# A change to a kernel

A Trainium2 kernel in raw Bass. Each change is traced through the code before it is run; then its result is given, and at the end why.

## The inputs

From the reference program:

~~~python
D_MODEL = 1024
BATCH = 1
SEQ = 1024
DEPTH = 1
DEC_BATCH = 1
DEC_SEQ = 64
PAST_LEN = 2048
CHUNK = 64
D_MIX = D_MODEL
POOL_WIDTH = D_MIX // 2
POOL_WINDOWS = (2, 4, 8, 16)
N_POOL_GROUPS = len(POOL_WINDOWS)
POOL_GROUP_W = POOL_WIDTH // N_POOL_GROUPS
POOL_HIST = max(POOL_WINDOWS) - 1
HEAD_DIM = 64
N_HEADS = (D_MIX - POOL_WIDTH) // HEAD_DIM
N_KV_HEADS = 2
GQ = N_HEADS // N_KV_HEADS
ATTN_WIDTH = N_HEADS * HEAD_DIM
KV_WIDTH = N_KV_HEADS * HEAD_DIM
IN_WIDTH = POOL_WIDTH + ATTN_WIDTH + 2 * KV_WIDTH
WINDOW = 128
PREV_CHUNKS = WINDOW // CHUNK
N_EXPERTS = 64
TOP_K = 6
N_EXPERT_GROUPS = 8
TOPK_GROUPS = 4
D_EXPERT = 256
D_SHARED = 256
ROUTED_SCALE = 2.5
EXPERT_BLOCK = 128
NORM_EPS = 1e-6
kernel_name = 'streaming_pool_swa_sink_moe'
_drawn_inputs = setup_inputs
def setup_inputs(seed: int = 0) -> dict:
    key = jax.random.key(seed)
    ks = jax.random.split(key, 24)
    def nrm(k, shape, scale):
        return jax.random.normal(k, shape, jnp.float32) * scale
    kv_rows = min(WINDOW, PAST_LEN)
    return {
        'x_prompt': nrm(ks[0], (BATCH, SEQ, D_MODEL), 1.0),
        'x_sample': nrm(ks[1], (DEC_BATCH, DEC_SEQ, D_MODEL), 1.0),
        'c_prompt': nrm(ks[2], (BATCH, D_MODEL), 1.0),
        'c_sample': nrm(ks[3], (DEC_BATCH, D_MODEL), 1.0),
        'state_pool': nrm(ks[4], (DEPTH, DEC_BATCH, POOL_HIST, POOL_WIDTH), 1.0),
        'cache_k': nrm(ks[5], (DEPTH, DEC_BATCH, kv_rows, N_KV_HEADS, HEAD_DIM), 1.0),
        'cache_v': nrm(ks[6], (DEPTH, DEC_BATCH, kv_rows, N_KV_HEADS, HEAD_DIM), 1.0),
        'w_ada': nrm(ks[7], (DEPTH, D_MODEL, 6 * D_MODEL), 0.5 * D_MODEL ** -0.5),
        'b_ada': nrm(ks[8], (DEPTH, 6 * D_MODEL), 0.02),
        'norm_gains': 1.0 + nrm(ks[9], (DEPTH, 4, D_MODEL), 0.05),
        'w_in': nrm(ks[10], (DEPTH, D_MODEL, IN_WIDTH), D_MODEL ** -0.5),
        'w_pool': nrm(ks[11], (DEPTH, N_POOL_GROUPS, POOL_GROUP_W, POOL_GROUP_W), POOL_GROUP_W ** -0.5),
        'pool_scale': 1.0 + nrm(ks[12], (DEPTH, POOL_WIDTH), 0.05),
        'attn_sinks': nrm(ks[13], (DEPTH, N_HEADS), 0.5),
        'w_out': nrm(ks[14], (DEPTH, D_MIX, D_MODEL), D_MIX ** -0.5),
        'w_router': nrm(ks[15], (DEPTH, D_MODEL, N_EXPERTS), D_MODEL ** -0.5),
        'router_bias': nrm(ks[16], (DEPTH, N_EXPERTS), 0.01),
        'w_gate': nrm(ks[17], (DEPTH, N_EXPERTS, D_MODEL, D_EXPERT), D_MODEL ** -0.5),
        'w_up': nrm(ks[18], (DEPTH, N_EXPERTS, D_MODEL, D_EXPERT), D_MODEL ** -0.5),
        'w_down': nrm(ks[19], (DEPTH, N_EXPERTS, D_EXPERT, D_MODEL), D_EXPERT ** -0.5),
        'ws_gate': nrm(ks[20], (DEPTH, D_MODEL, D_SHARED), D_MODEL ** -0.5),
        'ws_up': nrm(ks[21], (DEPTH, D_MODEL, D_SHARED), D_MODEL ** -0.5),
        'ws_down': nrm(ks[22], (DEPTH, D_SHARED, D_MODEL), D_SHARED ** -0.5),
    }
def setup_inputs(seed=0):
    import zlib
    import numpy as np
    out = dict(_drawn_inputs(seed))
    spreads = {}
    factors = {'attn_sinks': 8.0}
    for name, (base, spread) in spreads.items():
        noise = np.random.default_rng([zlib.crc32(name.encode()), seed]).standard_normal(out[name].shape)
        drawn = base * np.exp(spread * noise) if base else spread * noise
        out[name] = __import__('jax').numpy.asarray(drawn.astype(out[name].dtype))
    for name, factor in factors.items():
        out[name] = (out[name] * factor).astype(out[name].dtype)
    return out
~~~

## The kernel

This version passes the check below. Parts that the changes do not touch are left out, as marked.

~~~python
from contextlib import ExitStack
import concourse.bass as bass
from concourse import mybir
F32 = mybir.dt.float32
F32R = mybir.dt.float32r
BF16 = mybir.dt.bfloat16
I32 = mybir.dt.int32
U32 = mybir.dt.uint32
ALU = mybir.AluOpType
ACT = mybir.ActivationFunctionType
AX = mybir.AxisListType
P = 128
D = 1024
KD = D // P
SEQ, DEC = 1024, 64
N = SEQ + DEC
NT = -(-N // P)
ROWS = [min(P, N - P * t) for t in range(NT)]
CHUNK = 64
PW = 512
WINDOWS = (2, 4, 8, 16)
NG = len(WINDOWS)
HIST = max(WINDOWS) - 1
HD = 64
NJ = 4
KV = 128
WIN = 128
INW = PW + 512 + 2 * KV
NE, TOPK, EG, TOPG = 64, 6, 8, 4
DE = 256
KF = DE // P
SCALE_R = 2.5
EPS = 1e-6
MAX_TILES = -(-(N * TOPK + NE * P) // P)
GROUPS, GROUP = 7, 8
AHEAD = 3
assert NE - 1 + GROUPS * GROUP >= MAX_TILES and GROUP % 2 == 0 and NE % 2 == 0
TAB = NE + GROUPS * GROUP + AHEAD
RING = 4
HIS = 2
SBUF_AT = 16512
PIECES = 4
WSLOT = KD * 2 * DE + KF * D
UL = HIST + SEQ + HIST + DEC
US = HIST + SEQ
KL = SEQ + WIN + DEC
BLOCKS = [(0, 512), (512, 512), (1024, DEC)]
CHUNKS = [(0, 0, 64, "v", -1), (64, 0, 128, "v", 0)]
# ... lines 49 to 51 left out
def build(nc, x_prompt, x_sample, c_prompt, c_sample, state_pool, cache_k, cache_v, w_ada, b_ada,
# ... lines 53 to 55 left out
    with ExitStack() as ctx:
        def sb(name, shape, dt=F32):
            return ctx.enter_context(nc.sbuf_tensor(name, shape, dt))
        def sem(name):
            return ctx.enter_context(nc.semaphore(name))
        h2_rows = nc.dram_tensor("h2_rows", (N, D), F32, kind="Internal").ap()
        x1_rows = nc.dram_tensor("x1_rows", (N, D), F32, kind="Internal").ap()
        y_acc = nc.dram_tensor("y_acc", (N + P, D), F32, kind="Internal").ap()
        BIG, TR, XS, RW = RING * WSLOT, KD * N, NT * D, 4 * 2 * D
# ... lines 65 to 69 left out
        def f32r_at(name, where, n):
            return nc.alloc_sbuf_tensor_at(name, [P, n], F32R, offset=SBUF_AT + 4 * where)
# ... lines 72 to 74 left out
        MAT = KD * DE
# ... lines 76 to 114 left out
        def tr_at(at, n):
            return tr[:, at:at + n]
        xg = [tr_at(0, D), tr_at(D, D)]
        yw = [tr_at(2 * D, D), tr_at(3 * D, D)]
        oh = tr_at(4 * D, NT * P // 2).bitcast(BF16).rearrange("p (t s) -> p t s", t=NT)
        sg = tr_at(5 * D, DE)
        act_m = tr_at(5 * D + DE, DE)
        def f32r_tiles(name, where, k):
            return f32r_at(name, where, k * P)[:, :].rearrange("p (k n) -> p k n", k=k)
        xTh, xTl = f32r_tiles("xTh", BIG + 6 * D, KD), f32r_tiles("xTl", BIG + 7 * D, KD)
        aTh, aTl = f32r_tiles("aTh", BIG + 8 * D, KF), f32r_tiles("aTl", BIG + 5 * D + 2 * DE, KF)
        def at(a, n):
            return big[:, a:a + n]
# ... lines 128 to 150 left out
        def g_buf(n):
            at_g[0] += n
            assert at_g[0] <= WSLOT - 2 * D
            return at(at_g[0] - n, n)
# ... lines 155 to 157 left out
        def x1_t(t):
            return at(WSLOT + D * t, D)
        def y_t(t):
            return at((3 * WSLOT + D * t) % BIG, D)
        def xf(t):
            return xs[:, WSLOT + D * (t % 3):WSLOT + D * (t % 3 + 1)]
# ... lines 164 to 168 left out
        def s_buf(n):
            at_s[0] += n
            assert at_s[0] <= NT * D
            return xs[:, at_s[0] - n:at_s[0]]
# ... lines 173 to 188 left out
        def h_buf(n):
            at_h[0] += n
            assert at_h[0] <= 3 * 2 * D
            return hb[:, at_h[0] - n:at_h[0]]
# ... lines 193 to 200 left out
        def small_g(n, k=NT):
            return g_buf(n * k).rearrange("p (t n) -> p t n", t=k)
# ... lines 203 to 208 left out
        ps = ctx.enter_context(nc.psum_tensor("ps", [P, 8, 512], F32))
        def bank(b):
            return ps[:, b, :]
        def pair(b):
            return ps[:, b:b + 2, :].rearrange("p b n -> p (b n)")
# ... lines 214 to 243 left out
        misc_ev = sem("misc_ev")
        uz_s = sem("uz_s")
        proj_mm = sem("proj_mm")
        ev_s = sem("ev_s")
# ... lines 248 to 286 left out
        xh_s = sem("xh_s")
        xl_s = sem("xl_s")
        ath_s = sem("ath_s")
        x1_st = [sem(f"x1_st{b}") for b in range(3)]
        shg_mm = sem("shg_mm")
        shs_s = sem("shs_s")
        sha_s = sem("sha_s")
        sht_mm = sem("sht_mm")
        sht_s = sem("sht_s")
        shd_mm = sem("shd_mm")
        shy_s = sem("shy_s")
        shy_st = [sem(f"shy_st{b}") for b in range(2)]
        maskb_s = sem("maskb_s")
        rank_mm = sem("rank_mm")
        tables = sem("tables")
        gu_slot = [sem(f"gu_slot{s}") for s in range(RING)]
        dn_slot = [sem(f"dn_slot{s}") for s in range(RING)]
        gu_ready = sem("gu_ready")
        dn_ready = sem("dn_ready")
        round_gu = sem("round_gu")
        round_d = sem("round_d")
        lo_gu = sem("lo_gu")
        lo_d = sem("lo_d")
# ... lines 310 to 332 left out
        def chained(eng, s):
            n = [0]
            def link(ins):
                n[0] += 1
                ins.then_inc(s, 1)
                eng.wait_ge(s, n[0])
            return link
        def rows_of(prompt, sample, t):
            return prompt[0, P * t:P * (t + 1), :] if t < SEQ // P else sample[0, :, :]
# ... lines 342 to 349 left out
        N_U = len(groups)
        for g in range(3):
            groups.append(("v", g, 0, 0))
        N_V = len(groups)
# ... lines 354 to 356 left out
        N_PROJ = len(groups)
# ... lines 358 to 360 left out
        VECS = [(2, 0, 1), (3, 2, None), (4, 1, 2), (5, 3, 3)]
        LAST_U = N_V + 10
        ROWS_AT = [6, N_U, N_V + 3, N_V + 9]
        def evac_group(eng, n, kind, c, a, n_):
            src = bank(n % 4)
            def copy(out, in_):
                return eng.activation(out, in_, ACT.Copy)
            if kind == "v":
                if c < 2:
                    return copy(vt[:, 4 * c:4 * c + 4, :], src.rearrange("p (t n) -> p t n", t=4))
                return copy(vt[0:DEC, 9, :], src[0:DEC, 0:KV])
            if kind == "pool":
                out, sc = hT[:, c, a:a + n_], colv[:, 96 + c:97 + c]
                return eng.activation(out, src[:, 0:n_], ACT.Copy, scale=sc)
            if c < NG:
                to = HIST + a if a < SEQ else US + HIST
# ... lines 377 to 381 left out
        NCH = len(CHUNKS)
        def raw_of(e, m):
            return raw[m][:, bass.ds(((e + 1) & (RING - 1)) * WSLOT, MAT)]
        def lo_of(e, m, n=1):
            return lor[:, bass.ds(((e + 1) & (RING - 1)) * WSLOT + m * MAT, n * MAT)]
        def hi_of(e, m, n=1):
            if m == 2:
                return hi_dn[:, bass.ds((e & (HIS - 1)) * WSLOT, MAT)]
            return hi_gu[:, bass.ds((e & (HIS - 1)) * WSLOT + m * MAT, n * MAT)]
        def split_rest(eng, e, m):
            return eng.tensor_tensor(lo_of(e, m), raw_of(e, m), hi_of(e, m).bitcast(F32), ALU.subtract)
        def raw_at(m, s):
            return raw[m][:, s * WSLOT:s * WSLOT + MAT]
        def sh_raw(m):
            return raw_at(m, 3)
        def sh_lo(m):
            return lor[:, 3 * WSLOT + m * MAT:3 * WSLOT + (m + 1) * MAT]
        def sh_hi(m):
            return hi_dn[:, 0:MAT] if m == 2 else hi_gu[:, m * MAT:(m + 1) * MAT]
        def tiles(eng, tile, last):
            with eng.Fori(0, NE // 2 - 1) as p:
                tile(p * 2 + 1, 1)
                tile(p * 2 + 2, 0)
            with eng.Fori(0, GROUPS) as g:
                with eng.If(g * GROUP + (NE - 1) <= last):
                    with eng.Fori(0, GROUP // 2) as p:
                        for odd in (1, 0):
                            i = g * GROUP + p * 2 + (NE - odd)
                            with eng.If(i <= last):
                                tile(i, odd)
        def last_tile(eng, last, step):
            for odd in range(2):
                with eng.If((last & 1) == odd):
                    step(last, odd)
        block = ctx.enter_context(nc.Block())
        @block.sync
        def _(sp):
# ... lines 419 to 457 left out
            def load_gate_up(g, s):
                for m, v in enumerate((gate_v, up_v)):
                    src = v.rearrange("(g s) p n -> s g p n", s=RING)[s, bass.ds(g, 1)].rearrange("a p n -> (a p) n")
                    sp.dma_start(raw_at(m, (s + 1) % RING), src).then_inc(gu_slot[s], 16)
            def load_down(g, s):
                src = down_v.rearrange("(g s) p k n -> s g p k n", s=RING)[s, bass.ds(g, 1)].rearrange("a p k n -> (a p) k n")
                sp.dma_start(raw_at(2, (s + 1) % RING).rearrange("p (k n) -> p k n", k=KF), src).then_inc(dn_slot[s], 16)
            def load_expert(g, s):
                load_gate_up(g, s)
                load_down(g, s)
# ... lines 468 to 477 left out
                if 1 <= t < NT - 2:
                    u_ = t + 2
                    sp.wait_ge(x1_st[u_ % 3], 16 * (u_ // 3))
                    sp.wait_ge(h2a_s, t)
                    sp.dma_start(xf(u_)[0:ROWS[u_], :], rows_of(x_prompt, x_sample, u_)).then_inc(x_in[u_], 16)
                sp.wait_ge(h2_s, t + 1)
                sp.dma_start(h2_rows[P * t:P * t + ROWS[t], :], h2p[t % 2][0:ROWS[t], :]).then_inc(h2_st[t % 2], 16)
            sp.wait_ge(mix_mm, NT)
            sp.wait_ge(h2t_mm, NT)
            sp.wait_ge(h2_st[0], 16 * ((NT + 1) // 2))
            sp.wait_ge(h2_st[1], 16 * (NT // 2))
            sp.wait_ge(h2_s, NT)
            load_expert(0, 0)
            load_expert(0, 1)
            for t in range(NT):
                sp.wait_ge(shy_s, t + 1)
                sp.dma_start(y_acc[P * t:P * t + ROWS[t], :], shy[t % 2][0:ROWS[t], :]).then_inc(shy_st[t % 2], 16)
            for b in range(2):
                sp.wait_ge(shy_st[b], 16 * ((NT + 1 - b) // 2))
            for s in range(2):
                sp.wait_ge(gu_slot[s], 32)
                sp.sem_inc(gu_ready, 1)
                sp.wait_ge(dn_slot[s], 16)
                sp.sem_inc(dn_ready, 1)
            sp.wait_ge(shd_mm, NT)
            sp.wait_ge(tables, 1)
            for b in range(2):
                sp.wait_ge(gathered[b], 16)
            load_expert(0, 2)
            load_expert(0, 3)
            sp.wait_ge(gu_slot[2], 32)
            sp.sem_inc(gu_ready, 1)
            sp.wait_ge(dn_slot[2], 16)
            sp.sem_inc(dn_ready, 1)
            sp.wait_ge(gu_slot[RING - 1], 32)
            sp.sem_inc(gu_ready, 1)
            with sp.Fori(1, NE // RING) as g:
                for s in range(RING):
                    last_of = sp.value_load(lasti[0:1, :].rearrange("a (g s) -> a s g", s=RING)[:, s, bass.ds(g - 1, 1)],
                                            min_val=0, max_val=MAX_TILES - 1)
                    sp.wait_ge(gu_mm, last_of + 1)
                    load_gate_up(g, s)
                    if s == 0:
                        sp.wait_ge(dn_slot[RING - 1], g * 16)
                    else:
                        sp.wait_ge(dn_slot[s - 1], g * 16 + 16)
                    sp.sem_inc(dn_ready, 1)
                    sp.wait_ge(dn_mm, last_of + 1)
                    load_down(g, s)
                    sp.wait_ge(gu_slot[s], g * 32 + 32)
                    sp.sem_inc(gu_ready, 1)
            sp.wait_ge(dn_slot[RING - 1], 16 * NE // RING)
            sp.sem_inc(dn_ready, 1)
            for t in range(NT):
                if D * t % WSLOT == 0:
# ... lines 533 to 546 left out
        def _(pool):
# ... lines 548 to 578 left out
            pool.wait_ge(ada_mm, 4)
            pool.memset(u[:, :, 0:HIST], 0.0).then_inc(uz_s, 1)
            pool.wait_ge(row_mm, 4)
            for b in range(2):
                ins = pool.memset(qbd[b], 0.0)
            ins.then_inc(uz_s, 1)
            pool.wait_ge(uz_s, 2)
            pool.wait_ge(ev_s, N_PROJ - 3)
            for n, (qc, _, _, _, _) in enumerate(CHUNKS):
# ... lines 588 to 593 left out
            def rest(out, of, hi):
                return pool.tensor_tensor(out, of, hi.bitcast(F32), ALU.subtract)
            def sh_x(t):
                r = slice(0, ROWS[t])
                pool.wait_ge(xh_s, t + 1)
                rest(Xl[t % 2][:, :, r], hT[:, :, P * t:P * t + ROWS[t]], Xh[t % 2][:, :, r]).then_inc(xl_s, 1)
            for t in range(NT):
                r, c = slice(0, ROWS[t]), t // (SEQ // P)
# ... lines 602 to 614 left out
                    pool.wait_ge(wsh_hi, 2)
                    pool.tensor_tensor(sh_lo(1), sh_raw(1), sh_hi(1).bitcast(F32), ALU.subtract).then_inc(wsh_lo, 1)
            def sh_act(t):
                r = slice(0, ROWS[t])
                pool.wait_ge(ath_s, t + 1)
                rest(aTsl[:, :, r], actTs[:, :, r], aTsh[:, :, r]).then_inc(sht_s, 1)
            sh_x(1)
            for t in range(NT):
                r = slice(0, ROWS[t])
                if t >= 1:
                    sh_act(t - 1)
                pool.wait_ge(shs_s, 2 * (t + 1))
                if t >= 1:
                    pool.wait_ge(sht_mm, t)
                pool.tensor_tensor(acts[r, :], sgs[r, :], ups[r, :], ALU.mult).then_inc(sha_s, 1)
                if t + 2 < NT:
                    sh_x(t + 2)
            sh_act(NT - 1)
            for b in range(2):
                pool.wait_ge(shy_st[b], 16 * ((NT + 1 - b) // 2))
            pool.wait_ge(added, 32)
            gather_bound, add_bound = pool.to_reg(N - 1), pool.to_reg(N + P - 1)
            def gather(i, b):
                pool.wait_ge(idx_s, i + 1)
                pool.sem_inc(pool_turn, 1)
                pool.indirect_dma_start(out=xg[b], out_offset=None, in_=h2_rows,
                                        in_offset=bass.IndirectOffsetOnAxis(ap=idxg[b][:, 0:1], axis=0),
                                        bounds_check=gather_bound, oob_is_err=False).then_inc(gathered[b], 16)
            def scatter_add(i, b):
                pool.wait_ge(added, 16 * (i + 2))
                pool.wait_ge(yw_s, i + 2)
                pool.sem_inc(pool_turn, 1)
                pool.indirect_dma_start(out=y_acc, out_offset=bass.IndirectOffsetOnAxis(ap=idxs[b][:, 0:1], axis=0),
                                        in_=yw[b], in_offset=None, bounds_check=add_bound,
                                        compute_op=ALU.add).then_inc(added, 16)
            def down_rest(e):
                pool.wait_ge(round_d, e + 1)
                split_rest(pool, e, 2).then_inc(lo_d, 1)
            pool.wait_ge(shd_mm, NT)
            for b in range(2):
                ins = pool.memset(xg[b], 0.0)
            ins.then_inc(uz_s, 1)
            pool.wait_ge(uz_s, 3)
            gather(0, 0)
            gather(1, 1)
            pool.wait_ge(xt_mm, 1)
            gather(2, 0)
            down_rest(0)
            pool.wait_ge(xt_mm, 2)
            gather(3, 1)
            pool.wait_ge(tables, 1)
            last = pool.value_load(lasti[0:1, NE - 1:NE], min_val=NE - 1, max_val=MAX_TILES - 1)
            def tile(i, odd):
                f = pool.value_load(ftab[0:1, bass.ds(i, 1)], min_val=0, max_val=2)
                e = pool.value_load(etab[0:1, bass.ds(i, 1)], min_val=0, max_val=NE - 1)
                with pool.If(f > 0):
                    down_rest(e)
                pool.wait_ge(xt_mm, i + 2)
                gather(i + AHEAD, 1 - odd)
                scatter_add(i - 1, 1 - odd)
# ... lines 675 to 681 left out
        def _(act):
# ... lines 683 to 687 left out
            for g in range(3):
# ... lines 689 to 700 left out
                for t in three:
                    r = slice(0, ROWS[t])
                    act.activation(xb[t % 6][r, :], xb[t % 6][r, :], ACT.Copy, scale=rstd[r, t:t + 1]).then_inc(xn_s, 1)
                if g == 0:
                    for b in range(4):
                        act.wait_ge(ada_mm, b + 1)
                        act.activation(mrow[:, 512 * b:512 * (b + 1)], bank(b)[0:2, :], ACT.Copy).then_inc(mrow_s, 1)
            for n, (kind, c, a, n_) in enumerate(groups):
                act.wait_ge(proj_mm, n + 1)
                evac_group(act, n, kind, c, a, n_).then_inc(ev_s, 1)
                if n == N_PROJ - 1:
                    act.wait_ge(outs_mm, 2)
                    act.wait_ge(row_s, 8)
                    act.activation(outst_p[:, 0, :], bank(4)[0:HIST, :], ACT.Copy)
                    act.activation(outst_p[:, 1, :], bank(5)[0:HIST, :], ACT.Copy)
                    act.activation(outst_k[:, 0, :], bank(6)[:, 0:KV], ACT.Copy)
                    act.activation(outst_k[0:DEC, 1, :], bank(6)[0:DEC, KV:2 * KV], ACT.Copy).then_inc(outs_ev, 1)
                    act.wait_ge(outs_ev, 1)
                    act.dma_start(pool_p[0, 0], outst_p[:, 0, :]).then_inc(outs_st, 16)
# ... lines 720 to 722 left out
            def exps(n):
                b, nk = n % 3, CHUNKS[n][2]
                act.wait_ge(mx_s, n + 1)
                if n >= 3:
                    act.wait_ge(pt_mm, n - 2)
                act.activation(small[:, b, 3, :], small[:, b, 2, :], ACT.Exp)
                for j in range(NJ):
                    src = ps[:, 2 * (n % 2) + j // 2, 192 * (j % 2):192 * (j % 2) + nk]
                    ins = act.activation(probs[b][:, j, 0:nk], src, ACT.Exp, bias=small[:, b, 1, j:j + 1],
                                         scale=HD ** -0.5, accum_out=small[:, b, 4, j:j + 1])
                ins.then_inc(ex_s, 1)
            def copy_pta(n):
                act.wait_ge(pt_mm, n + 1)
                if n >= 2:
                    act.wait_ge(pv_mm, n - 1)
                nk = CHUNKS[n][2]
                if nk >= 128:
                    act.activation(pta[n % 2], bank(4).rearrange("p (j n) -> p j n", j=NJ), ACT.Copy).then_inc(pta_s, 1)
                else:
                    act.sem_inc(pta_s, 1)
            for m in range(NCH + 2):
                if m < NCH:
# ... lines 745 to 747 left out
            def h2t_copy(t):
                act.wait_ge(h2t_mm, t + 1)
                act.activation(hT[:, :, P * t:P * t + ROWS[t]],
                               pair(4).rearrange("p (k n) -> p k n", k=KD)[:, :, 0:ROWS[t]], ACT.Copy).then_inc(h2t_s, 1)
            def round_x(t):
                r = slice(0, ROWS[t])
                act.wait_ge(h2t_s, t + 1)
                if t >= 2:
                    act.wait_ge(shg_mm, t - 1)
                act.activation(Xh[t % 2][:, :, r], hT[:, :, P * t:P * t + ROWS[t]], ACT.Copy).then_inc(xh_s, 1)
            for t in range(NT):
                r = slice(0, ROWS[t])
                if t == NT - 1:
                    round_x(0)
                act.wait_ge(mix_mm, t + 1)
                if t >= 1:
                    act.wait_ge(h2_s, t)
                act.activation(junkf[r, :], pair(2 * (t % 2))[r, :], ACT.Square, accum_out=ss1[r, t:t + 1]).then_inc(ssm_s, 1)
                if t >= 1:
                    h2t_copy(t - 1)
                if 3 <= t < 6:
                    act.wait_ge(wsh_s, 48)
                    act.activation(sh_hi(t - 3), sh_raw(t - 3), ACT.Copy).then_inc(wsh_hi, 1)
                act.wait_ge(msm_s, t + 1)
                act.activation(r1[r, t:t + 1], ss1[r, t:t + 1], ACT.Sqrt).then_inc(sqm_s, 1)
                act.wait_ge(x1_s, t + 1)
                act.activation(junkf[r, :], xf(t)[r, :], ACT.Square, accum_out=ss2[r, t:t + 1]).then_inc(ssx_s, 1)
                act.wait_ge(msx_s, t + 1)
                act.activation(r2[r, t:t + 1], ss2[r, t:t + 1], ACT.Sqrt).then_inc(sqx_s, 1)
            h2t_copy(NT - 1)
            def sh_silu(t):
                r = slice(0, ROWS[t])
                act.wait_ge(shg_mm, t + 1)
                if t >= 1:
                    act.wait_ge(sha_s, t)
                act.activation(sgs[r, :], bank(2)[r, 0:DE], ACT.Silu).then_inc(shs_s, 1)
                act.activation(ups[r, :], bank(2)[r, DE:2 * DE], ACT.Copy).then_inc(shs_s, 1)
            def sh_tail(t):
                r = slice(0, ROWS[t])
                act.wait_ge(shd_mm, t + 1)
                if t >= 2:
                    act.wait_ge(shy_st[t % 2], 16 * (t // 2))
                act.activation(shy[t % 2][r, :], pair(0)[r, :], ACT.Copy).then_inc(shy_s, 1)
            def at_copy(t):
                r = slice(0, ROWS[t])
                act.wait_ge(sht_mm, t + 1)
                src = bank(3)[:, 0:DE].rearrange("p (k n) -> p k n", k=KF)[:, :, r]
                act.activation(actTs[:, :, r], src, ACT.Copy)
                act.activation(aTsh[:, :, r], src, ACT.Copy).then_inc(ath_s, 1)
            sh_silu(0)
            for b in range(3):
                act.wait_ge(x1_st[b], 16 * 3)
            act.wait_ge(h2a_s, NT)
            round_x(1)
            act.wait_ge(log_mm, NT)
            act.wait_ge(misc_ev, 3)
            act.activation(score[:, 0:8, :], bank(6).rearrange("p (t e) -> p t e", e=NE), ACT.Sigmoid)
            act.activation(score[0:DEC, 8, :], bank(7)[0:DEC, 0:NE], ACT.Sigmoid).then_inc(score_s, 1)
            for t in range(NT):
                if t >= 1:
                    at_copy(t - 1)
                    sh_silu(t)
                if t + 2 < NT:
                    round_x(t + 2)
                if t >= 1:
                    sh_tail(t - 1)
            at_copy(NT - 1)
            sh_tail(NT - 1)
            def round_gate_up(e):
                act.wait_ge(gu_ready, e + 1)
                for m in range(2):
                    act.activation(hi_of(e, m), raw_of(e, m), ACT.Copy).then_inc(round_gu, 1)
            def round_down(e):
                act.wait_ge(dn_ready, e + 1)
                act.activation(hi_of(e, 2), raw_of(e, 2), ACT.Copy).then_inc(round_d, 1)
            def round_next(i):
                f = act.value_load(ftab[0:1, bass.ds(i + 1, 1)], min_val=0, max_val=2)
                e = act.value_load(etab[0:1, bass.ds(i + 1, 1)], min_val=0, max_val=NE - 1)
                with act.If(f > 1):
                    round_gate_up(e + 1)
            def xt_copy(i):
                act.wait_ge(xt_mm, i + 1)
                act.activation(xTh, pair(0).rearrange("p (k n) -> p k n", k=KD), ACT.Copy).then_inc(xt_s, 1)
            def silu_of(i):
                act.wait_ge(gu_mm, i + 1)
                act.activation(sg, bank(4)[:, 0:DE], ACT.Silu).then_inc(silu_s, 1)
            def at_copy(i):
                act.wait_ge(at_mm, i + 1)
                act.activation(aTh, bank(5)[:, 0:DE].rearrange("p (k n) -> p k n", k=KF), ACT.Copy).then_inc(at_s, 1)
            def y_of(i, b):
                act.wait_ge(slot_col, i + 1)
                act.wait_ge(dn_mm, i + 1)
                act.activation(yw[b], pair(2), ACT.Copy, scale=wcol[b][:, 0:1]).then_inc(yw_s, 1)
            act.wait_ge(tables, 1)
            act.wait_ge(shd_mm, NT)
            round_gate_up(0)
            xt_copy(0)
            round_gate_up(1)
            round_down(0)
            silu_of(0)
            xt_copy(1)
            round_next(0)
            last = act.value_load(lasti[0:1, NE - 1:NE], min_val=NE - 1, max_val=MAX_TILES - 1)
            def tile(i, odd):
                f = act.value_load(ftab[0:1, bass.ds(i, 1)], min_val=0, max_val=2)
                e = act.value_load(etab[0:1, bass.ds(i, 1)], min_val=0, max_val=NE - 1)
                at_copy(i - 1)
                with act.If(f > 0):
                    round_down(e)
                act.wait_ge(gu_mm, i + 1)
                act.wait_ge(act_s, i)
                act.activation(sg, bank(4)[:, 0:DE], ACT.Silu).then_inc(silu_s, 1)
                xt_copy(i + 1)
                round_next(i)
                y_of(i - 1, 1 - odd)
# ... lines 863 to 877 left out
        def _(dve):
# ... lines 879 to 887 left out
            def mean_eps(s):
                return dve.tensor_scalar(s, s, 1.0 / D, EPS, ALU.mult, ALU.add)
            def rms_of_three(g):
                dve.wait_ge(ss_s, g + 1)
                mean_eps(ss[:, 3 * g:3 * g + 3]).then_inc(ms_s, 1)
                dve.wait_ge(sq_s, g + 1)
                dve.reciprocal(rstd[:, 3 * g:3 * g + 3], rstd[:, 3 * g:3 * g + 3]).then_inc(rstd_s, 1)
# ... lines 895 to 917 left out
            def pooling():
                dve.wait_ge(ev_s, N_U)
                dve.wait_ge(outs_mm, 1)
                dve.wait_ge(uz_s, 1)
                for g, w in enumerate(WINDOWS):
                    cur, s = u[:, g, :], 1
# ... lines 924 to 934 left out
            for i, (_, kind, gain_row) in enumerate(VECS):
# ... lines 936 to 947 left out
                for c in range(2):
# ... lines 949 to 954 left out
                    else:
                        dve.sem_inc(row_s, 1)
            pooling()
            def maxima(n):
                b, nk = n % 3, CHUNKS[n][2]
                dve.wait_ge(sc_mm, n + 1)
                if n >= 3:
                    dve.wait_ge(pr_s, n - 2)
                s = ps[:, 2 * (n % 2):2 * (n % 2) + 2, 0:384].rearrange("p a (c n) -> p a c n", c=2)[:, :, :, 0:nk]
                v = small[:, b, :, :]
                link(dve.tensor_reduce(v[:, 0, :], s, AX.X, ALU.max))
                link(dve.scalar_tensor_tensor(v[:, 0, :], v[:, 0, :], HD ** -0.5, sink[:, :], ALU.mult, ALU.max))
                link(dve.tensor_scalar(v[:, 1, :], v[:, 0, :], -1.0, None, ALU.mult))
                dve.tensor_tensor(v[:, 2, :], sink[:, :], v[:, 1, :], ALU.add).then_inc(mx_s, 1)
            def normalise(n):
                b, nk = n % 3, CHUNKS[n][2]
                v = small[:, b, :, :]
                dve.wait_ge(ex_s, n + 1)
                link(dve.tensor_tensor(v[:, 5, :], v[:, 3, :], v[:, 4, :], ALU.add))
                link(dve.reciprocal(v[:, 6, :], v[:, 5, :]))
                dve.tensor_tensor(probs[b][:, :, 0:nk], probs[b][:, :, 0:nk],
                                  v[:, 6, :].unsqueeze(2).to_broadcast([P, NJ, nk]), ALU.mult).then_inc(pr_s, 1)
            def copy_ptb(n):
                dve.wait_ge(pt_mm, n + 1)
                if n >= 2:
                    dve.wait_ge(pv_mm, n - 1)
                if CHUNKS[n][2] % 128:
                    dve.tensor_copy(ptb[n % 2], bank(5)[0:64, :].rearrange("p (j n) -> p j n", j=NJ)).then_inc(ptb_s, 1)
                else:
                    dve.sem_inc(ptb_s, 1)
            def copy_o(n):
                dve.wait_ge(pv_mm, n + 1)
                qc = CHUNKS[n][0]
                dve.tensor_copy(hT[:, NG:NG + NJ, qc:qc + CHUNK],
                                bank(6 + n % 2)[:, 0:NJ * CHUNK].rearrange("p (j n) -> p j n", j=NJ)).then_inc(o_s, 1)
# ... lines 990 to 1082 left out
            link(dve.tensor_scalar(cnt, tend[:, :], float(P), None, ALU.mult))
            ef = score[0:1, 0:4, :].rearrange("p t e -> p (t e)")[:, 0:TAB]
            step = NT * NE * TOPK // NE
            for a in range(0, TAB, step):
                m = min(step, TAB - a)
                past = rtmp[0:1, :].bitcast(BF16)[:, 0:m * NE].rearrange("p (i e) -> p i e", e=NE)
                link(dve.tensor_tensor(past, cnt[0:1, :].unsqueeze(1).to_broadcast([1, m, NE]),
                                       base[0:1, a:a + m].unsqueeze(2).to_broadcast([1, m, NE]), ALU.is_le))
                link(dve.tensor_reduce(ef[:, a:a + m], past, AX.X, ALU.add))
            link(dve.tensor_scalar(ef, ef, float(NE - 1), None, ALU.min))
            first = rtmp[0:1, 0:TAB]
            link(dve.memset(first[:, 0:1], 1.0))
            link(dve.tensor_tensor(first[:, 1:TAB], ef[:, 1:TAB], ef[:, 0:TAB - 1], ALU.is_gt))
            link(dve.tensor_scalar(rtmp[0:1, TAB:2 * TAB], ef, float(NE - 1), 1.0, ALU.is_lt, ALU.add))
            dve.tensor_tensor(ftab[:, :], first, rtmp[0:1, TAB:2 * TAB], ALU.mult)
            dve.tensor_copy(etab[:, :], ef).then_inc(tables, 1)
            dve.wait_ge(tables, 1)
            dve.wait_ge(shd_mm, NT)
            def one_hot(i, e=None):
                if e is None:
                    e = dve.value_load(etab[0:1, bass.ds(i, 1)], min_val=0, max_val=NE - 1)
                dve.scalar_tensor_tensor(oh, pos[:, bass.ds(e, 1), :].rearrange("p a t -> p t a").to_broadcast([P, NT, P]),
                                         base[:, bass.ds(i, 1)], iota1[:, :].unsqueeze(1).to_broadcast([P, NT, P]),
                                         ALU.subtract, ALU.is_equal).then_inc(oh_s, 1)
            def slots(i, b, first=False):
                s = bank(6)
                if not first:
                    dve.wait_ge(gathered[b], 8 * (i - b))
                dve.wait_ge(slot_mm, i + 1)
                dve.tensor_reduce(sl[:, 0:1], s[:, 0:2], AX.X, ALU.add)
                dve.tensor_reduce(wtab[:, bass.ds(i, 1)], s[:, 2:5], AX.X, ALU.add).then_inc(dstep, 1)
                dve.wait_ge(dstep, 2 * i + 1)
                dve.tensor_scalar(sl[:, 1:2], sl[:, 0:1], 0.0, padcol[:, 0:1], ALU.is_equal, ALU.mult).then_inc(dstep, 1)
                dve.wait_ge(dstep, 2 * i + 2)
                dve.scalar_tensor_tensor(itab[:, bass.ds(i, 1)], sl[:, 0:1], -1.0, sl[:, 1:2], ALU.add, ALU.add)
                dve.scalar_tensor_tensor(idxg[b][:, 0:1], sl[:, 0:1], -1.0, sl[:, 1:2], ALU.add, ALU.add).then_inc(idx_s, 1)
            def act_of(i):
                dve.wait_ge(silu_s, i + 1)
                dve.tensor_tensor(act_m, sg, bank(4)[:, DE:2 * DE], ALU.mult).then_inc(act_s, 1)
            def mat_rest(e, m):
                dve.wait_ge(round_gu, 2 * e + m + 1)
                split_rest(dve, e, m).then_inc(lo_gu, 1)
            def gate_up_rest(e):
                for m in range(2):
                    mat_rest(e, m)
            def xt_rest(i):
                dve.wait_ge(xt_s, i + 1)
                dve.tensor_tensor(xTl, pair(0).rearrange("p (k n) -> p k n", k=KD), xTh.bitcast(F32), ALU.subtract)\
                    .then_inc(xtl_s, 1)
            def at_rest(i):
                dve.wait_ge(at_s, i + 1)
                dve.tensor_tensor(aTl, bank(5)[:, 0:DE].rearrange("p (k n) -> p k n", k=KF), aTh.bitcast(F32), ALU.subtract)\
                    .then_inc(atl_s, 1)
            def slot_columns(i, b):
                dve.tensor_copy(wcol[b][:, 0:1], wtab[:, bass.ds(i, 1)])
                dve.tensor_copy(idxs[b][:, 0:1], itab[:, bass.ds(i, 1)]).then_inc(slot_col, 1)
            dve.sem_inc(yw_s, 1)
            one_hot(0)
            slots(0, 0, first=True)
# ... lines 1142 to 1154 left out
            def rests(i):
                f = dve.value_load(ftab[0:1, bass.ds(i + 1, 1)], min_val=0, max_val=2)
                e = dve.value_load(etab[0:1, bass.ds(i + 1, 1)], min_val=0, max_val=NE - 1)
                with dve.If(f > 1):
                    mat_rest(e + 1, 0)
                at_rest(i)
                with dve.If(f > 1):
                    mat_rest(e + 1, 1)
            rests(0)
            def tile(i, odd):
                act_of(i)
                xt_rest(i + 1)
                e = dve.value_load(etab[0:1, bass.ds(i + AHEAD + 1, 1)], min_val=0, max_val=NE - 1)
                slots(i + AHEAD, 1 - odd)
                dve.wait_ge(added, 16 * i)
                slot_columns(i - 1, 1 - odd)
                one_hot(i + AHEAD + 1, e)
                rests(i)
# ... lines 1173 to 1189 left out
        def _(pe):
# ... lines 1191 to 1193 left out
            def transposes(t):
                r = slice(0, ROWS[t])
                pe.wait_ge(xn_s, t + 1)
                if t >= 2:
                    pe.wait_ge(ht_s, t - 1)
                for k in range(KD):
                    ins = pe.transpose(pair(2 * (t % 2))[:, P * k:P * k + ROWS[t]], xb[t % 6][r, P * k:P * (k + 1)],
                                       ident[r, r])
                ins.then_inc(ht_mm, 1)
# ... lines 1203 to 1219 left out
            def ada_rows(i):
                pe.wait_ge(acc_s, 2 * KD * (i + 1))
                if i >= 1:
                    pe.wait_ge(row_s, 2 * i)
                for c in range(2):
                    for half in range(2):
                        ins = pe.matmul(bank((6 if c == 0 else 4) + half), ones[:, :], acc[c][:, 512 * half:512 * (half + 1)],
                                        start=True, stop=True)
                ins.then_inc(row_mm, 1)
# ... lines 1229 to 1268 left out
            def scores(n):
                b, (qc, kc, nk, _, _) = n % 2, CHUNKS[n]
                pe.wait_ge(qbd_s, 2 * (n + 1))
                if n >= 2:
                    pe.wait_ge(ex_s, n - 1)
                for j in range(NJ):
                    ins = pe.matmul(ps[:, 2 * b + j // 2, 192 * (j % 2):192 * (j % 2) + nk], qbd[b][:, j, :],
                                    kT[:, kc:kc + nk], start=True, stop=True)
                ins.then_inc(sc_mm, 1)
            def prob_t(n):
                b, nk = n % 3, CHUNKS[n][2]
                pe.wait_ge(pr_s, n + 1)
                if n >= 1:
                    pe.wait_ge(pta_s, n)
                    pe.wait_ge(ptb_s, n)
                for j in range(NJ):
                    if nk >= 128:
                        ins = pe.transpose(bank(4)[:, P * j:P * (j + 1)], probs[b][:, j, 0:128], ident[:, :])
                    if nk % 128:
                        ins = pe.transpose(bank(5)[0:64, P * j:P * (j + 1)], probs[b][:, j, nk - 64:nk], ident[:, :])
                ins.then_inc(pt_mm, 1)
# ... lines 1290 to 1316 left out
            def mix(t):
                if t >= 2:
                    pe.wait_ge(res_s, t - 1)
                for half in range(2):
                    for k in range(KD):
                        ins = pe.matmul(bank(2 * (t % 2) + half)[0:ROWS[t], :], hT[:, k, P * t:P * t + ROWS[t]],
                                        wo[:, k, 512 * half:512 * half + 512], start=(k == 0), stop=(k == KD - 1))
                ins.then_inc(mix_mm, 1)
            def h2_t(t):
                r = slice(0, ROWS[t])
                pe.wait_ge(h2_s, t + 1)
                if t >= 1:
                    pe.wait_ge(h2t_s, t)
                for k in range(KD):
                    ins = pe.transpose(pair(4)[:, P * k:P * k + ROWS[t]], h2p[t % 2][r, P * k:P * (k + 1)], ident[r, r])
                ins.then_inc(h2t_mm, 1)
            def logits(t):
                pe.wait_ge(h2t_s, t + 1)
                out = bank(6 + t // 8)[0:ROWS[t], NE * (t % 8):NE * (t % 8 + 1)]
                for k in range(KD):
                    ins = pe.matmul(out, hT[:, k, P * t:P * t + ROWS[t]], wrt[:, k, :], start=(k == 0), stop=(k == KD - 1))
                ins.then_inc(log_mm, 1)
# ... lines 1339 to 1345 left out
            def passes(out, at_h, at_l, w_h, w_l, k, first, last):
                pe.matmul(out, at_h[:, k, :], w_h, start=first, stop=False)
                pe.matmul(out, at_h[:, k, :], w_l, start=False, stop=False)
                return pe.matmul(out, at_l[:, k, :], w_h, start=False, stop=last)
            def swiglu_in(b, xh, xl, wh, wl):
                gh, gl = [w.rearrange("p (m k n) -> p m k n", m=2, k=KD) for w in (wh, wl)]
                for k in range(KD):
                    ins = passes(bank(b), xh, xl, gh[:, :, k, :], gl[:, :, k, :], k, k == 0, k == KD - 1)
                return ins
            def swiglu_out(b, ah, al, wh, wl):
                for half in range(2):
                    c = slice(512 * half, 512 * half + 512)
                    dh, dl = [w.rearrange("p (k n) -> p k n", k=KF) for w in (wh, wl)]
                    for k in range(KF):
                        ins = passes(bank(b + half), ah, al, dh[:, k, c], dl[:, k, c], k, k == 0, k == KF - 1)
                return ins
            at_lo = 3 * WSLOT
            def sh_in(t):
                pe.wait_ge(xl_s, t + 1)
                if t >= 1:
                    pe.wait_ge(shs_s, 2 * t)
                swiglu_in(2, Xh[t % 2], Xl[t % 2], hi_gu[:, 0:2 * MAT], lor[:, at_lo:at_lo + 2 * MAT]).then_inc(shg_mm, 1)
            def sh_out(t):
                pe.wait_ge(sht_s, t + 1)
                if t >= 1:
                    pe.wait_ge(shy_s, t)
                swiglu_out(0, aTsh, aTsl, hi_dn[:, 0:MAT], lor[:, at_lo + 2 * MAT:at_lo + 3 * MAT]).then_inc(shd_mm, 1)
            def sh_t(t):
                r = slice(0, ROWS[t])
                pe.wait_ge(sha_s, t + 1)
                if t >= 1:
                    pe.wait_ge(shd_mm, t)
                for k in range(KF):
                    ins = pe.transpose(bank(3)[:, P * k:P * k + ROWS[t]], acts[r, P * k:P * (k + 1)], ident[r, r])
                ins.then_inc(sht_mm, 1)
# ... lines 1381 to 1383 left out
            h2_t(NT - 1)
            logits(NT - 1)
            pe.wait_ge(res_s, NT)
            for t in range(NT):
                if t >= 1:
                    sh_t(t - 1)
                    sh_in(t)
                if t >= 1:
                    sh_out(t - 1)
                if t == 4:
                    pe.wait_ge(maskb_s, 1)
                    for tt in range(NT + 1):
                        out = bank(6)[:, NE * tt:NE * (tt + 1)] if tt < 8 else bank(7)[:, NE * (tt - 8):NE * (tt - 7)]
                        for s in range(min(tt + 1, NT)):
                            ins = pe.matmul(out, (triub if s == tt else onesb)[:, :], maskb[:, s, :],
                                            start=(s == 0), stop=(s == min(tt, NT - 1)))
                    ins.then_inc(rank_mm, 1)
            sh_t(NT - 1)
            sh_out(NT - 1)
            def expert(i):
                return pe.value_load(etab[0:1, bass.ds(i, 1)], min_val=0, max_val=NE - 1)
            def slots(i, e=None, first=False):
                e = expert(i) if e is None else e
                if not first:
                    pe.wait_ge(idx_s, i)
                pe.wait_ge(oh_s, i + 1)
                for t in range(NT):
                    ins = pe.matmul(bank(6)[:, 0:5], oh[:, t, :], wp[:, t, bass.ds(e, 1), :].rearrange("p a c -> p (a c)"),
                                    start=(t == 0), stop=(t == NT - 1))
                ins.then_inc(slot_mm, 1)
            def x_t(i, b):
                pe.wait_ge(gathered[b], 8 * (i - b) + 16)
                for k in range(KD):
                    ins = pe.transpose(pair(0)[:, P * k:P * (k + 1)], xg[b][:, P * k:P * (k + 1)], ident[:, :])
                ins.then_inc(xt_mm, 1)
            def expert_in(i, e):
                pe.wait_ge(lo_gu, 2 * e + 2)
                pe.wait_ge(xtl_s, i + 1)
                swiglu_in(4, xTh, xTl, hi_of(e, 0, 2), lo_of(e, 0, 2)).then_inc(gu_mm, 1)
            def act_t(i):
                pe.wait_ge(act_s, i + 1)
                for k in range(KF):
                    ins = pe.transpose(bank(5)[:, P * k:P * (k + 1)], act_m[:, P * k:P * (k + 1)], ident[:, :])
                ins.then_inc(at_mm, 1)
            def expert_out(i, e):
                pe.wait_ge(yw_s, i + 1)
                pe.wait_ge(lo_d, e + 1)
                pe.wait_ge(atl_s, i + 1)
                swiglu_out(2, aTh, aTl, hi_of(e, 2), lo_of(e, 2)).then_inc(dn_mm, 1)
            pe.wait_ge(tables, 1)
            slots(0, first=True)
            slots(1)
            pe.wait_ge(shy_s, NT)
            x_t(0, 0)
            slots(2)
            expert_in(0, expert(0))
            x_t(1, 1)
            slots(3)
            last = pe.value_load(lasti[0:1, NE - 1:NE], min_val=NE - 1, max_val=MAX_TILES - 1)
            def tile(i, odd):
                e_out, e_in, e_next = expert(i - 1), expert(i), expert(i + AHEAD)
                act_t(i - 1)
                expert_in(i, e_in)
                x_t(i + 1, 1 - odd)
                slots(i + AHEAD, e_next)
                expert_out(i - 1, e_out)
            tiles(pe, tile, last)
            act_t(last)
            expert_out(last, expert(last))
_INS = ["x_prompt", "x_sample", "c_prompt", "c_sample", "state_pool", "cache_k", "cache_v", "w_ada", "b_ada",
        "norm_gains", "w_in", "w_pool", "pool_scale", "attn_sinks", "w_out", "w_router", "router_bias",
        "w_gate", "w_up", "w_down", "ws_gate", "ws_up", "ws_down"]
_OUTS = [(1, SEQ, D), (1, DEC, D), (1, 1, HIST, PW), (1, 1, WIN, 2, HD), (1, 1, WIN, 2, HD),
         (1, 1, HIST, PW), (1, 1, WIN, 2, HD), (1, 1, WIN, 2, HD)]
def kernel(**inputs):
# ... lines 1459 to 1464 left out
    for name in _INS:
# ... lines 1466 to 1471 left out
        args.append(nc.dram_tensor(f"in_{name}_dram", a.shape, _mybir.dt.from_np(a.dtype), kind="ExternalInput").ap())
    for i, shape in enumerate(_OUTS):
        args.append(nc.dram_tensor(f"out_{i}_dram", shape, F32, kind="ExternalOutput").ap())
# ... lines 1475 to 1478 left out
~~~

## The check

Each version is built for the chip and then run in the instruction-level simulator with its race detector on. The run must end, and the outputs must be finite and agree with the reference within bounds. A version can fail by a data race, a semaphore race, a deadlock, NaN or inf, wrong values, a read of memory that it has not written, or a refusal by the build. The simulator fills memory that was never written with NaN and refuses most reads of bytes that still belong to an earlier tile.

## Change 1, to the kernel above

~~~diff
--- before.py
+++ after.py
@@ -629,6 +629,10 @@
                 pool.tensor_tensor(acts[r, :], sgs[r, :], ups[r, :], ALU.mult).then_inc(sha_s, 1)
                 if t + 2 < NT:
                     sh_x(t + 2)
+            pool.wait_ge(xl_s, NT)
+            for b in range(2):
+                ins = pool.memset(xg[b], 0.0)
+            ins.then_inc(uz_s, 1)
             sh_act(NT - 1)
             for b in range(2):
                 pool.wait_ge(shy_st[b], 16 * ((NT + 1 - b) // 2))
@@ -650,10 +654,6 @@
             def down_rest(e):
                 pool.wait_ge(round_d, e + 1)
                 split_rest(pool, e, 2).then_inc(lo_d, 1)
-            pool.wait_ge(shd_mm, NT)
-            for b in range(2):
-                ins = pool.memset(xg[b], 0.0)
-            ins.then_inc(uz_s, 1)
             pool.wait_ge(uz_s, 3)
             gather(0, 0)
             gather(1, 1)
@@ -775,6 +775,13 @@
                 act.wait_ge(msx_s, t + 1)
                 act.activation(r2[r, t:t + 1], ss2[r, t:t + 1], ACT.Sqrt).then_inc(sqx_s, 1)
             h2t_copy(NT - 1)
+            def round_gate_up(e):
+                act.wait_ge(gu_ready, e + 1)
+                for m in range(2):
+                    act.activation(hi_of(e, m), raw_of(e, m), ACT.Copy).then_inc(round_gu, 1)
+            def round_down(e):
+                act.wait_ge(dn_ready, e + 1)
+                act.activation(hi_of(e, 2), raw_of(e, 2), ACT.Copy).then_inc(round_d, 1)
             def sh_silu(t):
                 r = slice(0, ROWS[t])
                 act.wait_ge(shg_mm, t + 1)
@@ -812,14 +819,9 @@
                 if t >= 1:
                     sh_tail(t - 1)
             at_copy(NT - 1)
+            act.wait_ge(shg_mm, NT)
+            round_gate_up(0)
             sh_tail(NT - 1)
-            def round_gate_up(e):
-                act.wait_ge(gu_ready, e + 1)
-                for m in range(2):
-                    act.activation(hi_of(e, m), raw_of(e, m), ACT.Copy).then_inc(round_gu, 1)
-            def round_down(e):
-                act.wait_ge(dn_ready, e + 1)
-                act.activation(hi_of(e, 2), raw_of(e, 2), ACT.Copy).then_inc(round_d, 1)
             def round_next(i):
                 f = act.value_load(ftab[0:1, bass.ds(i + 1, 1)], min_val=0, max_val=2)
                 e = act.value_load(etab[0:1, bass.ds(i + 1, 1)], min_val=0, max_val=NE - 1)
@@ -840,7 +842,6 @@
                 act.activation(yw[b], pair(2), ACT.Copy, scale=wcol[b][:, 0:1]).then_inc(yw_s, 1)
             act.wait_ge(tables, 1)
             act.wait_ge(shd_mm, NT)
-            round_gate_up(0)
             xt_copy(0)
             round_gate_up(1)
             round_down(0)
@@ -1097,7 +1098,7 @@
             dve.tensor_tensor(ftab[:, :], first, rtmp[0:1, TAB:2 * TAB], ALU.mult)
             dve.tensor_copy(etab[:, :], ef).then_inc(tables, 1)
             dve.wait_ge(tables, 1)
-            dve.wait_ge(shd_mm, NT)
+            dve.wait_ge(xl_s, NT)
             def one_hot(i, e=None):
                 if e is None:
                     e = dve.value_load(etab[0:1, bass.ds(i, 1)], min_val=0, max_val=NE - 1)
@@ -1398,8 +1399,6 @@
                             ins = pe.matmul(out, (triub if s == tt else onesb)[:, :], maskb[:, s, :],
                                             start=(s == 0), stop=(s == min(tt, NT - 1)))
                     ins.then_inc(rank_mm, 1)
-            sh_t(NT - 1)
-            sh_out(NT - 1)
             def expert(i):
                 return pe.value_load(etab[0:1, bass.ds(i, 1)], min_val=0, max_val=NE - 1)
             def slots(i, e=None, first=False):
@@ -1430,9 +1429,11 @@
                 pe.wait_ge(lo_d, e + 1)
                 pe.wait_ge(atl_s, i + 1)
                 swiglu_out(2, aTh, aTl, hi_of(e, 2), lo_of(e, 2)).then_inc(dn_mm, 1)
+            sh_t(NT - 1)
             pe.wait_ge(tables, 1)
             slots(0, first=True)
             slots(1)
+            sh_out(NT - 1)
             pe.wait_ge(shy_s, NT)
             x_t(0, 0)
             slots(2)
~~~

### Trace

1. The hunks, in order.
 - Pool: the memset of `xg[0]`, `xg[1]` (`tr` 0..2D) with its `uz_s` increment moves from after `wait_ge(shd_mm, NT)` to before `sh_act(NT - 1)`, behind `wait_ge(xl_s, NT)`.
 - ACT: the definitions of `round_gate_up` and `round_down` move up.
 - ACT: `round_gate_up(0)` moves in front of `sh_tail(NT - 1)`, behind a new `wait_ge(shg_mm, NT)`. It reads `raw`, writes `hi_gu`, waits on `gu_ready` and increments `round_gu`.
 - ACT: its old place, after `tables` and `shd_mm`, is removed.
 - DVE: `wait_ge(shd_mm, NT)` before the one-hots becomes `wait_ge(xl_s, NT)`. It covers `oh` (`tr` from 4D).
 - PE: `sh_t(8)` stays ahead of the `tables` wait; `sh_out(8)` moves after `slots(1)` (banks 3, 0 and 1).

2. Pool memset: are the old bytes dead? NT is 9. `xg` lies in `tr`, whose size `TR = KD * N` fits `hT`, although that binding is left out. The last printed readers of `hT` are `round_x(8)` on ACT and `sh_x(8)` on Pool. `sh_x(8)` waits `xh_s` 9 and increments `xl_s` to 9, so `xl_s >= 9` implies both reads are done. The logits are covered too: ACT's `wait_ge(log_mm, NT)` stands ahead of `round_x(2)`. `sh_x(8)` is issued at t = 6, so the wait can be met. `uz_s` goes 2 to 3 as before, since Pool waited for 2 earlier. A Pool memset into SBUF is legal. Closed for `hT`; whether other shared-expert buffers lie in `tr` is on left-out lines.

3. DVE wait: can it be met? `xl_s` 9 needs `round_x(8)` (ACT, t = 6) and `sh_x(8)`, neither of which depends on DVE's one-hots. `oh` overwrites `hT` bytes, closed by the same count.

4. PE order: does `slots(0)` before `sh_out(8)` clash? `slots` writes bank 6, while `sh_out` writes banks 0 and 1. Bank 6 held rank sums, which DVE must have used before `tables`, and PE waits on `tables`. `slots(1)` waits `idx_s` 1 (DVE `slots(0, 0, first=True)`) and `oh_s` 2. The DVE lines after `slots(0, ...)` are left out, so the place of `one_hot(1)` is unseen. `sh_out(8)` waits `sht_s` 9, from `sh_act(8)` on Pool, which follows the memset and needs `ath_s` 9 from ACT's `at_copy(8)`. That precedes the moved rounding. No cycle in those lines.

5. ACT rounding, memory: `hi_of(0, 0)` and `hi_of(0, 1)` are `hi_gu` slot 0, the same bytes as `sh_hi(0)` and `sh_hi(1)`. Their reader is `sh_in`; its ninth call makes `shg_mm` 9. The new wait closes that overwrite.

6. ACT rounding, waits: who makes `gu_ready >= 1`? The call begins with `act.wait_ge(gu_ready, e + 1)`, here 1. The increments are `sp.sem_inc(gu_ready, 1)`: two in `for s in range(2)`, two for slots 2 and 3, and 15 * 4 = 60 in the Fori, 64 in all. That matches 64 experts, so no unseen increment is missing from the count.

7. What must SP pass before the first of them? Its program order is: `load_expert(0, 0)`, `load_expert(0, 1)`, then `for t in range(NT): sp.wait_ge(shy_s, t + 1)` with the `y_acc` stores, then both `shy_st` waits, then the loop holding the increment.
 - t = 0 needs `shy_s` 1, from `sh_tail(0)` inside ACT's loop at t = 1.
 - t = 4 needs 5, from `sh_tail(4)` at ACT's t = 5.
 - t = 7 needs 8, from `sh_tail(7)` at ACT's t = 8.
 - t = 8 needs 9, from `sh_tail(8)`, the only remaining increment of `shy_s`.

 After the change `sh_tail(NT - 1)` follows `round_gate_up(0)` on ACT. ACT holds at `gu_ready >= 1` with `shy_s` at 8; SP holds at `shy_s >= 9` with `gu_ready` at 0. The loads of slot 0 may have landed, but only SP announces them.

8. Can another engine break this? Only ACT's `sh_tail` raises `shy_s`, and only SP raises `gu_ready`. PE then also stops at `wait_ge(shy_s, NT)`, and Pool at `shy_st[0]` 80, of which only 64 arrives. Before the change ACT reached the rounding after `sh_tail(8)`, so the cycle is new. The Trainium skill's page on debugging hangs names an unsatisfiable set of semaphore waits as such a cause.

9. Weighing: the ACT and SP cycle is independent of timing and data. An earlier race through the weakened DVE or Pool wait would need a buffer overlap on unseen lines; the printed ones show none. The forecast is a hang with ACT at `gu_ready` and SP at `shy_s` 9.

Verdict before the run: it deadlocks (chance of passing: 2 in 100).

### Result

The version deadlocked.

~~~text
DeadlockException: Deadlock detected!
simulate(): machine quiescent with 10 timeline(s) still parked — deadlock:
  Core 0: SP waits for ACT, ACT waits for SP.
  The program has branches, so an instruction said to be still to come may never run.
  Core 0: SP is stuck at I-263 (DMACopy, kernel.py:494): shy_s (Sem202) is 8 and must be >= 9. ACT I-1693 (Activation, kernel.py:797) would add 1, but comes 3 instructions after I-1689, where ACT is stuck.
  Core 0: ACT is stuck at I-1689 (Activation, kernel.py:781): gu_ready (Sem216) is 0 and must be >= 1. SP I-267 (EventSemaphore, just after kernel.py:494) would add 1, but comes 2 instructions after I-263, where SP is stuck; 7 more instructions would add to it.
  Core 0: PL is stuck at I-756 (EventSemaphore, just after kernel.py:595): shy_st0 (Sem203) is 64 and must be >= 80. SP I-263 (DMACopy, kernel.py:494) would add 16, but SP is stuck at it.
  Core 0: DVE is stuck at I-3403 (TensorTensor, kernel.py:392): round_gu (Sem218) is 0 and must be >= 1. ACT I-1689 (Activation, kernel.py:781) would add 1, but ACT is stuck at it; 13 more instructions would add to it.
  Core 0: PE is stuck at I-6222 (EventSemaphore, just before kernel.py:1416): shy_s (Sem
~~~

## Trying a fix

Step 7 found this cycle. The message's SP line (`shy_s` 8 of 9) and ACT line (`gu_ready` 0 of 1) are its two holds; the Pool, DVE and PE lines follow. SP must announce its landed loads ahead of the `shy_s` loop, which keeps ACT's early rounding.

~~~diff
--- before.py
+++ after.py
@@ -490,9 +490,4 @@
             load_expert(0, 0)
             load_expert(0, 1)
-            for t in range(NT):
-                sp.wait_ge(shy_s, t + 1)
-                sp.dma_start(y_acc[P * t:P * t + ROWS[t], :], shy[t % 2][0:ROWS[t], :]).then_inc(shy_st[t % 2], 16)
-            for b in range(2):
-                sp.wait_ge(shy_st[b], 16 * ((NT + 1 - b) // 2))
             for s in range(2):
                 sp.wait_ge(gu_slot[s], 32)
@@ -500,4 +495,9 @@
                 sp.wait_ge(dn_slot[s], 16)
                 sp.sem_inc(dn_ready, 1)
+            for t in range(NT):
+                sp.wait_ge(shy_s, t + 1)
+                sp.dma_start(y_acc[P * t:P * t + ROWS[t], :], shy[t % 2][0:ROWS[t], :]).then_inc(shy_st[t % 2], 16)
+            for b in range(2):
+                sp.wait_ge(shy_st[b], 16 * ((NT + 1 - b) // 2))
             sp.wait_ge(shd_mm, NT)
             sp.wait_ge(tables, 1)
~~~

The moved loop waits only for SP's own issued loads, so `gu_ready` reaches 1 without `shy_s`, and `sh_tail(8)` follows. The counts stay the same. `round_down(0)` still waits `shd_mm` 9 before it overwrites `hi_dn`, and `shg_mm` 9 guards `hi_gu`. The remaining risk is a race past the old stop, in left-out DVE lines or buffer placements. The printed guards make a pass likely. Chance of passing: 88 in 100.

The patched version passed the check.

The run confirms the cure in the simulator; the patched version was not run on a chip. "SP must announce its landed loads ahead of the `shy_s` loop" is too strong: announcing slot 0's gate and up loads inside that loop, before its wait for `shy_s` 9, would break the cycle too. The patch orders more than needed: every `y_acc` store of that loop now waits for both experts' loads, which gives up their overlap.

## Why change 1 failed

The rule comes from the code: two engines must not each stand at a wait whose remaining increments lie later in the other's program. The kernel before the change called `round_gate_up(0)` after `sh_tail(NT - 1)`, so ACT's last `shy_s` increment never waited for `gu_ready`; from SP's `y_acc` stores it needed only `shy_st[0]` 64, which the stores of t = 0, 2, 4 and 6 give.

A chip would hang too (not run): the engines follow the same program order and waits, and the Trainium skill's page on debugging hangs lists unsatisfiable semaphore waits as a cause.

The trace in hindsight. The forecast of the change was right, by the real cause; steps 6 and 7 decided it and hold. Step 5 names only `sh_in` as the reader of `sh_hi(0)` and `sh_hi(1)`, but Pool's printed `sh_lo(1)` line also reads `sh_hi(1)`. That line stands before `sh_x(8)` on Pool, and `sh_in(8)` waits for `xl_s` 9, so `shg_mm` 9 covers this read as well.

Steps 2 and 4 left doubts on unprinted lines: what else lies in `tr`, and where `one_hot(1)` stands. The deadlock alone did not settle the first. The patched version keeps the moved memset, the weakened DVE wait and the PE order, and it passed the simulator, so the check objects to none of them; that settles nothing about the chip.

To carry over. When a call that begins with a semaphore wait is moved earlier on one engine, list every wait the signalling engine must pass before the increment that meets that wait, and check that none needs, directly or through another engine, an instruction now placed after the moved call.
